# A change to a kernel

A Trainium2 kernel in raw Bass. Each change is traced through the code before it is run; then its result is given, and at the end why.

## The inputs

From the reference program:

~~~python
D_MODEL = 1024
BATCH = 1
SEQ = 256
DEPTH = 1
RET_WIDTH = D_MODEL
RET_HEADS = 8
RET_HEAD_DIM = RET_WIDTH // RET_HEADS
RET_CHUNK = 128
ROPE_BASE = 10000.0
LRU_WIDTH = D_MODEL
LRU_BLOCKS = 8
LRU_BLOCK_DIM = LRU_WIDTH // LRU_BLOCKS
LRU_C = 8.0
CONV_WIDTH = 4
MIX_WIDTH = RET_WIDTH + LRU_WIDTH
IN_SPLITS = (RET_WIDTH, 2 * RET_WIDTH, 3 * RET_WIDTH, 4 * RET_WIDTH, 4 * RET_WIDTH + LRU_WIDTH)
IN_WIDTH = 4 * RET_WIDTH + 2 * LRU_WIDTH
NORM_EPS = 1e-6
DEPTH_2 = 2
CTX_LEN = 256
GRID_W = 64
N_BRANCH = 3
BRANCH_W = D_MODEL // 2
HEAD_DIM = 64
ML_HEADS = 4
ML_HEAD_DIM = BRANCH_W // ML_HEADS
ML_CHUNK = 64
GQA_HEADS = BRANCH_W // HEAD_DIM
GQA_KV_HEADS = 2
GQA_GROUP = GQA_HEADS // GQA_KV_HEADS
NA_HEADS = BRANCH_W // HEAD_DIM
NA_WIN_R = 8
NA_WIN_C = 16
Q_BLOCK = 128
ROPE_THETA = 10000.0
FFN_DIM = ((8 * D_MODEL // 3 + 127) // 128) * 128
CONV_K = 3
EPS = 1e-6
IN_SPLITS_2 = tuple(sum(IN_SIZES[:i + 1]) for i in range(len(IN_SIZES) - 1))
def setup_inputs(seed=0):
    out = dict(first_inputs(seed))
    for name, value in second_inputs(seed + 1).items():
        if name != "x":
            out[name + "_2"] = value
    return out
def setup_inputs(seed=0):
    import zlib
    import numpy as np
    out = dict(_drawn_inputs(seed))
    spreads = {}
    factors = {'conv_b': 2.829,
     'gate_a_b': 34.225,
     'gate_x_b': 23.445,
     'g_post_ffn_2': 2.762,
     'g_ml_out_2': 3.097,
     'g_q_2': 8.0,
     'g_k_2': 8.0,
     'na_rpb_2': 25.557,
     'conv_b_2': 5.458}
    for name, (base, spread) in spreads.items():
        noise = np.random.default_rng([zlib.crc32(name.encode()), seed]).standard_normal(out[name].shape)
        drawn = base * np.exp(spread * noise) if base else spread * noise
        out[name] = jnp.asarray(drawn.astype(out[name].dtype))
    for name, factor in factors.items():
        out[name] = (out[name] * factor).astype(out[name].dtype)
    return out
~~~

## The kernel

This version passes the check below. Parts that the changes do not touch are left out, as marked.

~~~python
from contextlib import ExitStack
import numpy as np
import concourse.bass as bass
from concourse import mybir
F32 = mybir.dt.float32
F32R = mybir.dt.float32r
ACT = mybir.ActivationFunctionType
ALU = mybir.AluOpType
AX = mybir.AxisListType
P = 128
D = 1024
KD = D // P
T = 256
NT = T // P
TT = 2 * T
COLS = 512
KP = 2
# ... lines 18 to 20 left out
MOD_CHUNKS = 6 * D // COLS
EPS = 1e-6
# ... lines 23 to 25 left out
HD = 64
BW = 512
FF = 2816
FB = FF // P
GRID = 64
WIN = 16
LAYERS = 2
# ... lines 33 to 53 left out
def ml_ranges(d, s, first):
    tiles = [t for t in range(first, 4) if ml_allowed(d, s, t)]
# ... lines 56 to 66 left out
def chunk(name, l, first, end, tiles=KD):
    return [(name, l, c, k) for c in range(first, end) for k in range(0, tiles, KP)]
def stream():
# ... lines 70 to 79 left out
    for l in range(LAYERS):
# ... lines 81 to 86 left out
        mods = chunk("w_mod", l + 1, 0, MOD_CHUNKS) if l + 1 < LAYERS else []
        for piece in chunk("w_up", l, 0, FB // 2):
            out += [piece] + mods[:1]
            mods = mods[1:]
# ... lines 91 to 93 left out
def build(nc, wst, x_in, ctx_in, vec_in, tab_in, rot_in, decay_in, gatew_in, rowg_in, gout_in, bias_in, out, plan,
# ... lines 95 to 97 left out
    KB = 1024
    def sb(name, shape, at, dt=F32):
        return nc.alloc_sbuf_tensor_at(name, shape, dt, offset=base + int(at))
    resid = [sb("resid_c", [P, NT, D], 0), sb("resid_x", [P, NT, D], 8 * KB)]
    hT_hi = sb("hT_hi", [P, KD, TT], 16 * KB, F32R)
    hT_lo = sb("hT_lo", [P, KD, TT], 32 * KB, F32R)
# ... lines 104 to 106 left out
    R = 96 * KB
    C = R + 88.0625 * KB
    decay = sb("decay", [P, HEADS, T], 0)
    xT_hi = sb("xT_hi", [P, KD, T], 16 * KB, F32R)
    xT_lo = sb("xT_lo", [P, KD, T], 24 * KB, F32R)
# ... lines 112 to 130 left out
    S = R
    xn = sb("xn", [P, 2 * NT, D], S)
    o_mix = sb("o_mix", [P, 2 * NT, D], S)
# ... lines 134 to 143 left out
    ptmp = sb("ptmp", [P, 4, TT], R + 48.0625 * KB)
# ... lines 145 to 154 left out
    fT_hi = sb("fT_hi", [P, FB, TT], R, F32R)
    fT_lo = sb("fT_lo", [P, FB, TT], R + 44 * KB, F32R)
    o_ffn = sb("o_ffn", [P, 2 * NT, D], 16 * KB)
    at = [C]
    def small(name, shape, dt=F32):
        n = 4 * int(np.prod(shape[1:]))
        t = sb(name, shape, at[0], dt)
        at[0] += (n + 31) // 32 * 32
        return t
# ... lines 164 to 171 left out
    acol = small("acol", [P, 2 * NT, 2, GATE_ROWS])
    scol = small("scol", [P, KD, 2])
    gcol = small("gcol", [P, KD, 2])
    ones = small("ones", [P, 1])
    zero = small("zero", [P, 1])
    ss = small("ss", [P, 64])
    rs = small("rs", [P, 64])
# ... lines 179 to 187 stand in the diff
        return mod_st[:, 0:4 * KD].rearrange("p (k f) -> p k f", f=4)[:, :, j:j + 2]
    def V(name, i=0, n=1):
        return vec[:, VAT[name] + i:VAT[name] + i + n]
    bank = [es.enter_context(nc.psum_tensor(f"bank{b}", [P, 512], F32)) for b in range(8)]
# ... lines 192 to 203 left out
    class Counter:
        def __init__(self, name):
            self.name, self.sem, self.n = name, es.enter_context(nc.semaphore(name)), 0
        def next(self, key):
            self.n += 1
            plan[(self.name, key)] = (self.name, self.n)
            return self.sem, 1
        def at(self, key):
            assert planning or (self.name, key) in plan, (self.name, key)
            name, n = plan.get((self.name, key), (self.name, 1))
            return by_name[name], n
    acol_ready = Counter("acol_ready")
    ak_raw = Counter("ak_raw")
    ak_ready = Counter("ak_ready")
    aq_ready = Counter("aq_ready")
    bias_used = Counter("bias_used")
# ... lines 220 to 227 stand in the diff
    ffn_prod = Counter("ffn_prod")
    ffn_silu = Counter("ffn_silu")
    floor_ready = Counter("floor_ready")
    gate_used = Counter("gate_used")
    h1_ready = Counter("h1_ready")
    hT_hi_ready = Counter("hT_hi_ready")
    hT_ready = Counter("hT_ready")
    hT_tmp_ready = Counter("hT_tmp_ready")
    k_ready = Counter("k_ready")
    lam_ready = Counter("lam_ready")
    lam_scaled = Counter("lam_scaled")
    log_ready = Counter("log_ready")
    lru_a = Counter("lru_a")
    lru_clamped = Counter("lru_clamped")
    lru_e2 = Counter("lru_e2")
    lru_gated = Counter("lru_gated")
    lru_hi = Counter("lru_hi")
    lru_ix = Counter("lru_ix")
    lru_mult = Counter("lru_mult")
    lru_y = Counter("lru_y")
    merged_hi = Counter("merged_hi")
    merged_ready = Counter("merged_ready")
    merged_sum = Counter("merged_sum")
    ml_e = Counter("ml_e")
    ml_exp = Counter("ml_exp")
    ml_root = Counter("ml_root")
    ml_ss = Counter("ml_ss")
    ml_w_ready = Counter("ml_w_ready")
    ml_y = Counter("ml_y")
    mod_c_ready = Counter("mod_c_ready")
    mod_hi_ready = Counter("mod_hi_ready")
    mod_st_ready = Counter("mod_st_ready")
# ... lines 260 to 266 stand in the diff
    qk_root = Counter("qk_root")
    qk_ss = Counter("qk_ss")
    resid_ready = Counter("resid_ready")
    ret_hi = Counter("ret_hi")
    ret_root = Counter("ret_root")
    ret_var = Counter("ret_var")
    ret_y = Counter("ret_y")
    root_ready = Counter("root_ready")
    rows_ready = Counter("rows_ready")
    xT_hi_ready = Counter("xT_hi_ready")
    xT_ready = Counter("xT_ready")
# ... lines 278 to 285 stand in the diff
    pools = {"rot": [0, 1, 2, 3, 4, 5], "acc": [6, 7], "gemm": [0, 1, 2, 3], "side": [4, 5]}
    fills = [0] * 8
    pieces = [0]
    def take(pe, key, pool="rot"):
        b = pools[pool][turn[pool] % len(pools[pool])]
        turn[pool] += 1
        if uses[b]:
            pe.wait_ge(bank_drained[b], uses[b])
        uses[b] += 1
        plan[("bank", key)] = b, uses[b]
        return bank[b]
# ... lines 297 to 301 left out
    def psum(key):
        return bank[plan.get(("bank", key), (0, 1))[0]]
    def filled_at(key):
        kind, b, n, _ = plan.get(("filled", key), ("bank", 0, 1, 0))
        return bank_filled[b] if kind == "bank" else piece_used, n
    def drained_at(key):
        b, n = plan.get(("bank", key), (0, 1))
        return bank_drained[b], n
    class Beside:
        def __init__(self, steps, every=1, skip=0):
# ... lines 312 to 319 left out
    class Steps:
# ... lines 321 to 323 left out
        def next(self):
            return self.tell(self.chain, self.chain.n)
        def tell(self, counter, key):
            inc = counter.next(key)
            self.at = counter.name, counter.n
            return inc
        def drain(self, key):
            b, n = plan.get(("bank", key), (0, 1))
            self.at = f"bank_drained{b}", n
            return bank_drained[b], 1
        def last(self):
            return by_name[self.at[0]], self.at[1]
        def mark(self, counter, key):
            plan[(counter.name, key)] = self.at
    A, W = Steps("act_chain"), Steps("dve_chain")
    with nc.Block() as block:
# ... lines 340 to 355 left out
        def _(pool):
# ... lines 357 to 363 left out
            for s in range(RING):
                split_lo(0, s, True)
            with pool.Fori(1, NPIECES // RING) as i:
                for s in range(RING):
# ... lines 368 to 374 stand in the diff
                    s = pieces[0] % RING
# ... lines 376 to 381 stand in the diff
                        for n, (oc, wc, xcols) in enumerate(subs):
                            for kk in range(KP):
                                k = p * KP + kk
                                for t, (w, x) in enumerate(((w_hi, x_hi), (w_hi, x_lo), (w_lo, x_hi))):
                                    wa, xa = w[:, s, kk, wc], x[:, k, xcols]
                                    st, mv_ = (wa, xa) if weights_stationary else (xa, wa)
                                    mm = pe.matmul(held[key][:, oc], st, mv_, start=(k == 0 and t == 0 and n == 0),
                                                   stop=(k == tiles - 1 and t == 2), skip_group_check=True)
                        if key == banks[-1][0]:
                            mm.then_inc(piece_used, 1)
                            if p == tiles // KP - 1:
                                plan[("filled", key)] = ("piece", 0, pieces[0], pieces[0])
                        elif p == tiles // KP - 1:
                            mm.then_inc(*filled(key))
                        if beside:
                            beside.slot()
                    if steps is not None:
                        next(steps, None)
            def blocks_T(key, n, x, xs):
                nt = xs.stop - xs.start
# ... lines 402 to 416 stand in the diff
                    for _ in range(idle):
                        yield
                    if p == 0:
                        ps = take(pe, key, "acc")
# ... lines 421 to 433 left out
            def mod_turn(l, c):
                pe.wait_ge(*drained_at(("mod", l, c)))
# ... lines 436 to 441 left out
            for t in range(NT):
                pe.wait_ge(*xn_ready.at(("b1", t)))
            for g in range(KD // 2):
                ps = take(pe, ("xT", g))
                for j in range(2):
                    for t in range(NT):
                        mm = pe.transpose(ps[:, j * T + t * P:j * T + (t + 1) * P],
# ... lines 449 to 455 stand in the diff
                ps = take(pe, ("gate", n))
                pe.matmul(ps[:, 0:T], gatew[:, 0, n, :], xc[:, n, :], start=True, stop=True)
                mm = pe.matmul(ps[:, T:2 * T], gatew[:, 1, n, :], xc[:, n, :], start=True, stop=True)
                mm.then_inc(*filled(("gate", n)))
            def every_third():
                for c in range(MODS_IN):
                    for _ in mod_chunk(0, c, 12 // MODS_IN - 1):
# ... lines 463 to 469 stand in the diff
                if c % (12 // MODS_IN) == 0 and c:
                    mod_turn(0, c // (12 // MODS_IN) - 1)
                if 4 <= c < 8:
                    gate(2 * (c - 4))
                    gate(2 * (c - 4) + 1)
            def ret_scores(h):
                pe.wait_ge(*q_ready.at(h // 2))
                pe.wait_ge(*k_ready.at(h // 2))
# ... lines 478 to 480 left out
                mm.then_inc(*filled(("rs", h)))
            def ret_out(h):
                pe.wait_ge(*drained_at(("rs", h)))
# ... lines 484 to 508 left out
            pe.wait_ge(*lru_y.at(HEADS - 1))
            pe.wait_ge(*drained_at(("ry", HEADS - 1)))
            for c in range(2):
                gemm_tok(("out", c), [0, 1], mix_hi, mix_lo, tiles=2 * KD)
            def next_mods(l):
                if l < LAYERS:
                    for c in range(MOD_CHUNKS):
# ... lines 516 to 539 stand in the diff
                every = slice(0, TT)
                tts = list(range(4))
                q_tts = [2, 3] if last else tts
                qs = slice(T, TT) if last else every
                sets = [1] if last else [0, 1]
                q0 = q_tts[0] * P
                norm_T(l, "mix", tts)
                def turn_heads():
                    for t in q_tts:
                        pe.wait_ge(*aq_ready.at((l, t)))
# ... lines 550 to 554 left out
                    for t in tts:
                        pe.wait_ge(*ak_ready.at((l, t)))
# ... lines 557 to 561 left out
                def attention(kind, q_, k_, v_, prob):
# ... lines 563 to 581 left out
                    def a_out(u):
# ... lines 583 to 595 left out
                        else:
                            mm.then_inc(*probT_used.next((kind, l, h, t)))
# ... lines 598 to 606 left out
                banks = [((("kv", l), g), [(slice(j * T, (j + 1) * T), slice(0, T),
                                           slice((2 * g + j) * P, (2 * g + j + 1) * P)) for j in range(2)])
                         for g in range(2)]
                outs = [(key, take(pe, key), subs, False) for key, subs in banks]
                gkey = ("gates", l)
                outs.append((gkey, take(pe, gkey), [(every, slice(T, T + P), every)], True))
                for p in range(KD // KP):
                    s = pieces[0] % RING
# ... lines 615 to 620 stand in the diff
                                k = p * KP + kk
                                for t, (w, x) in enumerate(((w_hi, hT_hi), (w_hi, hT_lo), (w_lo, hT_hi))):
                                    wa, xa = w[:, s, kk, wc], x[:, k, xcols]
                                    st, mv_ = (wa, xa) if stationary else (xa, wa)
# ... lines 625 to 686 left out
                def merge(b, beside=None):
                    for half in range(2):
                        gemm_T(("zg", l, b, half), qs, hT_hi, hT_lo, beside=beside)
                        if half == 0:
                            if b == 0:
                                turn_mlstm()
                            pe.wait_ge(*yT_ready.at((l, b)))
                        gemm_T(("br", l, b, half), qs, yT_hi, yT_lo, tiles=BW // P, beside=beside)
                def turn_mlstm():
                    pe.wait_ge(*ml_y.at(l))
                    for h in range(MH):
                        ps = take(pe, ("my", l, h), "side")
                        for t in q_tts:
                            mm = pe.transpose(ps[:, t * P:(t + 1) * P], ptmp[:, t, h * P:(h + 1) * P], ident)
                        mm.then_inc(*filled(("my", l, h)))
                na = Beside(attention("na", nqT, nkT, nv, nprob), NA_EVERY, NA_SKIP if last else 2 * NA_SKIP)
                merge(0, na)
# ... lines 704 to 717 stand in the diff
                    for _ in mods:
# ... lines 719 to 728 stand in the diff
            a = nc.scalar
            def split_hi(upto):
                while hi_done[0] < min(upto, NPIECES):
# ... lines 732 to 735 left out
                    a.activation(w_hi[:, p % RING].rearrange("p k n -> p (k n)"), w_raw[:, p % RING, :],
                                 ACT.Copy).then_inc(hi_ready, 1)
                    hi_done[0] += 1
            def ahead(key):
                split_hi(plan.get(("filled", key), (0, 0, 0, 0))[3] + RING - 1)
# ... lines 741 to 821 left out
            for h in range(HEADS + 2):
# ... lines 823 to 834 left out
                if h >= 1:
                    ahead(("ry", h - 1))
                    act.wait_ge(*filled_at(("ry", h - 1)))
                    a.activation(mix_hi[:, h - 1, :], psum(("ry", h - 1))[:, 0:T], ACT.Copy)\
                        .then_inc(*A.tell(ret_hi, h - 1))
            act.dma_start(gout_row[:], gout_in).then_inc(gout_loaded, 16)
            act.dma_start(resid[0][:], ctx_in).then_inc(ctx_loaded, 16)
            ahead((("out", 1), 1))
            for t in range(NT):
                act.wait_ge(*h1_ready.at(t))
                a.activation(v1[:, t, :], resid[1][:, t, :], ACT.Square, accum_out=ss[:, t:t + 1]).then_inc(*A.next())
            act.wait_ge(*A.last())
            a.activation(ss[:, 2:4], ss[:, 0:2], ACT.Copy, scale=1.0 / D, bias=EPS).then_inc(*A.next())
            act.wait_ge(*A.last())
            a.activation(rs[:, 0:2], ss[:, 2:4], ACT.Sqrt).then_inc(*A.tell(root_ready, "b1out"))
            def norm(l, which, tts):
                for t in tts:
                    if (l, which) == (0, "mix") and t < 2:
# ... lines 853 to 883 stand in the diff
                q_tts = [2, 3] if last else tts
                t0 = q_tts[0] * P
                nq = TT - t0
                norm(l, "mix", tts)
                def slots(keys, evacuate, tiles=KD, beside=None):
                    for p in range(tiles // KP):
# ... lines 890 to 909 left out
                def attention(kind, q_, prob):
                    units = [(h, t) for h in range(AH) for t in q_tts]
                    n = len(units)
                    def exponential(u):
# ... lines 914 to 922 left out
                        a.activation(prob[:, u % 4, 0:nk], psum((kind, "s", l, h, t))[:, 0:nk], ACT.Exp,
                                     bias=att[:, u % 4, 0:1], accum_out=att[:, u % 4, 1:2])\
# ... lines 925 to 939 left out
                    def output(u):
                        h, t = units[u]
                        if h % 2 == 1 and t == q_tts[-1]:
                            key = (kind, "o", l, h // 2)
                            ahead(key)
                            act.wait_ge(*filled_at(key))
                            a.activation(q_[:, h // 2, t0:TT], psum(key)[:, t0:TT], ACT.Copy).then_inc(*A.drain(key))
# ... lines 947 to 1034 left out
                def merge(b, beside=None):
                    per = 512 // nq
                    for half in range(2):
# ... lines 1038 to 1049 left out
                        if half == 1 and b < 2:
# ... lines 1051 to 1055 left out
                            for j in range(4):
                                a.activation(yT_hi[:, j, t0:TT], (gqT, nqT)[b][:, j, t0:TT], ACT.Copy)\
                                    .then_inc(*A.tell(yT_hi_ready, (l, b + 1, j)))
                na = Beside(attention("na", nqT, nprob), NA_EVERY, NA_SKIP if last else 2 * NA_SKIP)
                merge(0, na)
                merge(1, na)
                merge(2)
                for k in range(KD):
# ... lines 1064 to 1079 stand in the diff
                    for g in range(4 // per):
                        key = (("up", l, c), g)
                        ahead(key)
                        act.wait_ge(*filled_at(key))
                        if c and g == 0:
                            act.wait_ge(*fT_ready.at((l, c - 1)))
                        for j in range(per):
                            q = g * per + j
                            blk = 2 * c + q % 2 + (FB if q >= 2 else 0)
                            a.activation(conv[:, q, t0:TT], psum(key)[:, j * nq:(j + 1) * nq], ACT.Identity,
                                         scale=V(f"ffn_w{l}", 2 * FB + blk), bias=V(f"ffn_b{l}", blk))\
                                .then_inc(*(A.tell(conv_mid, (l, c, g)) if j == per - 1 else A.next()))
                    if not last:
                        mod_rows(l + 1, c)
                        if c == FB // 2 - 1:
                            mod_rows(l + 1, MOD_CHUNKS - 1)
                    act.wait_ge(*conv_done.at((l, c)))
                    a.activation(conv[:, 2:4, t0:TT], conv[:, 2:4, t0:TT], ACT.Silu).then_inc(*A.tell(ffn_silu, (l, c)))
# ... lines 1098 to 1112 stand in the diff
            act.wait_ge(out_stored, 16)
        @block.vector
        def _(dve):
# ... lines 1116 to 1121 stand in the diff
            v.reciprocal(rs[:, 2:4], rs[:, 0:2]).then_inc(*W.next())
            dve.wait_ge(*W.last())
            for t in range(NT):
                v.tensor_scalar(xn1[:, t, :], resid[1][:, t, :], rs[:, 2 + t:3 + t], None, ALU.mult)\
                    .then_inc(*W.tell(xn_ready, ("b1", t)))
            dve.wait_ge(*mod_hi_ready.at(0))
            v.tensor_tensor(mod_cols_of(2), mod_c[:], mod_cols_of(0).bitcast(F32), ALU.subtract)\
                .then_inc(*W.tell(mod_st_ready, 0))
            dve.wait_ge(*lam_ready.at(0))
            v.tensor_scalar(lam[:, 3, :], V("lambda", 0, HEADS), -1.0, 0.0, ALU.mult, ALU.max).then_inc(*W.next())
            dve.wait_ge(*W.last())
            v.tensor_tensor(lam[:, 2, :], lam[:, 2, :], lam[:, 3, :], ALU.add).then_inc(*W.next())
            dve.wait_ge(*W.last())
            v.tensor_scalar(lam[:, 0, :], lam[:, 2, :], -8.0, None, ALU.mult).then_inc(*W.next())
            v.tensor_scalar(lam[:, 1, :], lam[:, 2, :], -16.0, None, ALU.mult).then_inc(*W.tell(lam_scaled, 0))
            for g in range(KD // 2):
                dve.wait_ge(*xT_hi_ready.at(g))
# ... lines 1139 to 1265 left out
            dve.wait_ge(*root_ready.at("b1out"))
            v.reciprocal(rs[:, 2:4], rs[:, 0:2]).then_inc(*W.next())
# ... lines 1268 to 1270 left out
            for t in range(NT):
                v.scalar_tensor_tensor(resid[1][:, t, :], resid[1][:, t, :], rs[:, 2 + t:3 + t], gout_row[:],
                                       ALU.mult, ALU.mult).then_inc(*W.tell(resid_ready, (0, "mix", 2 + t)))
            def norm(l, which, tts):
                o = 0 if which == "mix" else 3
                pre = V(f"g_pre_{which}{l}", 0, KD)
                dve.wait_ge(*W.last())
                v.tensor_scalar(scol[:], modT[:, l, 8 * (o + 1):8 * (o + 2), :], 1.0, None, ALU.add).then_inc(*W.next())
                dve.wait_ge(*W.last())
# ... lines 1280 to 1293 stand in the diff
                    dve.wait_ge(*filled_at(key))
                    if k >= 4:
                        dve.wait_ge(*hT_hi_ready.at((l, which, k - 4)))
                    parts = [(1, T, TT)] if t0 else [(0, 0, T), (1, T, TT)]
                    for n, (s, u0, u1) in enumerate(parts):
                        v.tensor_scalar(ptmp[:, k % 4, u0:u1], psum(key)[:, u0:u1], scol[:, k, 1 - s:2 - s],
                                        modT[:, l, 8 * o + k, 1 - s:2 - s], ALU.mult, ALU.add)\
                            .then_inc(*(W.drain(key) if n == len(parts) - 1 else W.next()))
                    W.mark(hT_tmp_ready, (l, which, k))
                    if k:
                        norm_lo(l, which, k - 1, t0)
                norm_lo(l, which, KD - 1, t0)
            def norm_lo(l, which, k, t0):
# ... lines 1307 to 1352 stand in the diff
                q_tts = [2, 3] if last else tts
                t0 = q_tts[0] * P
                nq = TT - t0
                sets = [1] if last else [0, 1]
                G = GATE_ROWS
                norm(l, "mix", tts)
                dve.wait_ge(*log_ready.at(l))
# ... lines 1360 to 1594 left out
                def merge(b, beside=None):
                    per = 512 // nq
                    banks = 4 // per
# ... lines 1598 to 1617 left out
                def branch(b, half, g, per):
                    key = (("br", l, b, half), g)
                    dve.wait_ge(*filled_at(key))
                    dve.wait_ge(*drained_at((("zg", l, b, half), g)))
# ... lines 1622 to 1624 left out
                    if b == 0:
                        v.tensor_tensor(m, ps, gate, ALU.mult).then_inc(*W.drain(key))
                        W.mark(gate_used, (l, b, half, g))
                    else:
                        v.tensor_tensor(gate, ps, gate, ALU.mult).then_inc(*W.drain(key))
                        dve.wait_ge(*W.last())
                        v.tensor_tensor(m, m, gate, ALU.add).then_inc(*W.tell(gate_used, (l, b, half, g)))
                na = Beside(attention("na", nprob), NA_EVERY, NA_SKIP if last else 2 * NA_SKIP)
                merge(0, na)
                merge(1, na)
                merge(2)
# ... lines 1636 to 1643 stand in the diff
                    for g in range(4 // per):
                        key = (("up", l, c), g)
                        dve.wait_ge(*conv_mid.at((l, c, g)))
                        for tap in (0, 2):
                            if tap == 2:
                                dve.wait_ge(*W.last())
                            for j in range(per):
# ... lines 1651 to 1655 left out
                                v.scalar_tensor_tensor(dst, src, V(f"ffn_w{l}", tap * 2 * FB + blk), dst, ALU.mult, ALU.add)\
                                    .then_inc(*(W.drain(key) if tap == 2 and j == per - 1 else W.next()))
                            W.mark(conv_done, (l, c))
                    dve.wait_ge(*ffn_silu.at((l, c)))
                    v.tensor_tensor(conv[:, 0:2, t0:TT], conv[:, 0:2, t0:TT], conv[:, 2:4, t0:TT], ALU.mult)\
                        .then_inc(*W.tell(ffn_prod, (l, c)))
                    if not last and c:
                        mod_cols(l + 1, c - 1)
                    dve.wait_ge(*fT_hi_ready.at((l, c)))
                    v.tensor_tensor(fT_lo[:, 2 * c:2 * c + 2, t0:TT], conv[:, 0:2, t0:TT],
                                    fT_hi[:, 2 * c:2 * c + 2, t0:TT].bitcast(F32), ALU.subtract)\
                        .then_inc(*W.tell(fT_ready, (l, c)))
# ... lines 1668 to 1674 stand in the diff
    cols = np.asarray(cols)
    block = np.where(cols >= 0, w[:, np.maximum(cols, 0)], np.zeros((), w.dtype))
    return block.reshape(-1, KP, P, COLS).transpose(0, 2, 1, 3).reshape(-1, P, KP * COLS)
def chunk_columns(name, c):
    r = np.arange
    if name == "w_in":
        first = [8, 9, 10, 11, 0, 1, 2, 3, 4, 5, 6, 7][c]
        return r(first * COLS, (first + 1) * COLS)
    if name == "w_in_2":
# ... lines 1684 to 1693 left out
        if c < 9:
            first = [None, aq, mq, mk, mv, mo, nq, nq + BW, nq + 2 * BW][c]
# ... lines 1696 to 1738 left out
def shape_tables():
# ... lines 1740 to 1748 left out
    half = HD // 2
# ... lines 1750 to 1812 left out
~~~

## The check

Each version is built for the chip and then run in the instruction-level simulator with its race detector on. The run must end, and the outputs must be finite and agree with the reference within bounds. A version can fail by a data race, a semaphore race, a deadlock, NaN or inf, wrong values, a read of memory that it has not written, or a refusal by the build. The simulator fills memory that was never written with NaN and refuses most reads of bytes that still belong to an earlier tile. The race detector takes semaphore waits and drains, with what follows from them, as order. Queue order serves between TensorE's matmuls and transposes, except in the row-tile case below; on another engine it does not order a compute instruction's write after an earlier compute instruction's read, whatever the distance. It also counts as data races, when nothing orders them, two engines on one PSUM bank and 32-partition quadrant, reads included; two matmuls from different row tiles of one tiling mode into one bank and quadrant; and two Pool instructions in which different Q7 cores both read or both write the same 16 partitions, the cores being counted from each operand's start partition. A wait on an engine's compute instruction covers its earlier compute instructions. Most reads of SBUF or PSUM bytes last written under another tensor's name are refused, padding included.

## Change 1, to the kernel above

~~~diff
--- before.py
+++ after.py
@@ -179,9 +179,13 @@
     att = small("att", [P, 4, 4])
     lam = small("lam", [P, 4, HEADS])
     bnst = small("bnst", [P, 4, 8])
-    diag = sb("diag", [P, 2, P], R + 86.5 * KB)
+    eps = small("eps", [P, 1])
     rows_at = at[0]
     rows = small("rows", [P, 5, TT])
+    gain_mix = sb("gain_mix", [P, 2, D], R + 56.0625 * KB)
+    gain_ffn = sb("gain_ffn", [P, 2, D], rows_at)
+    junk_mix = sb("junk_mix", [P, 4, COLS], R + 48.0625 * KB)
+    junk_ffn = sb("junk_ffn", [P, 4, COLS], 32 * KB)
     conv = sb("conv", [P, 4, TT], rows_at)
     ident = tab[:, TAT["ident"]:TAT["ident"] + P]
     def mod_cols_of(j):
@@ -220,8 +224,6 @@
     conv_done = Counter("conv_done")
     conv_mid = Counter("conv_mid")
     conv_ready = Counter("conv_ready")
-    diag_ready = Counter("diag_ready")
-    diag_used = Counter("diag_used")
     exp_done = Counter("exp_done")
     fT_hi_ready = Counter("fT_hi_ready")
     fT_ready = Counter("fT_ready")
@@ -260,7 +262,6 @@
     neg_max = Counter("neg_max")
     post_ms = Counter("post_ms")
     post_root = Counter("post_root")
-    post_ss = Counter("post_ss")
     probT_used = Counter("probT_used")
     prob_ready = Counter("prob_ready")
     q_ready = Counter("q_ready")
@@ -278,8 +279,13 @@
     xn_ready = Counter("xn_ready")
     yT_hi_ready = Counter("yT_hi_ready")
     yT_ready = Counter("yT_ready")
+    gcol_ready = Counter("gcol_ready")
+    gain_ready = Counter("gain_ready")
+    stat_ready = Counter("stat_ready")
+    recip_ready = Counter("recip_ready")
+    xn_odd_ready = Counter("xn_odd_ready")
     zo_ready = Counter("zo_ready")
-    by_name = {c.name: c.sem for c in (acol_ready, ak_raw, ak_ready, aq_ready, bias_used, conv_done, conv_mid, conv_ready, diag_ready, diag_used, exp_done, fT_hi_ready, fT_ready, ffn_prod, ffn_silu, floor_ready, gate_used, h1_ready, hT_hi_ready, hT_ready, hT_tmp_ready, k_ready, lam_ready, lam_scaled, log_ready, lru_a, lru_clamped, lru_e2, lru_gated, lru_hi, lru_ix, lru_mult, lru_y, merged_hi, merged_ready, merged_sum, ml_e, ml_exp, ml_root, ml_ss, ml_w_ready, ml_y, mod_c_ready, mod_hi_ready, mod_st_ready, neg_max, post_ms, post_root, post_ss, probT_used, prob_ready, q_ready, qk_root, qk_ss, resid_ready, ret_hi, ret_root, ret_var, ret_y, root_ready, rows_ready, xT_hi_ready, xT_ready, xn_ready, yT_hi_ready, yT_ready, zo_ready)}
+    by_name = {c.name: c.sem for c in (acol_ready, ak_raw, ak_ready, aq_ready, bias_used, conv_done, conv_mid, conv_ready, exp_done, fT_hi_ready, fT_ready, ffn_prod, ffn_silu, floor_ready, gate_used, h1_ready, hT_hi_ready, hT_ready, hT_tmp_ready, k_ready, lam_ready, lam_scaled, log_ready, lru_a, lru_clamped, lru_e2, lru_gated, lru_hi, lru_ix, lru_mult, lru_y, merged_hi, merged_ready, merged_sum, ml_e, ml_exp, ml_root, ml_ss, ml_w_ready, ml_y, mod_c_ready, mod_hi_ready, mod_st_ready, neg_max, post_ms, post_root, probT_used, prob_ready, q_ready, qk_root, qk_ss, resid_ready, ret_hi, ret_root, ret_var, ret_y, root_ready, rows_ready, xT_hi_ready, xT_ready, xn_ready, yT_hi_ready, yT_ready, gcol_ready, gain_ready, stat_ready, recip_ready, xn_odd_ready, zo_ready)}
     by_name.update({f"bank_drained{b}": bank_drained[b] for b in range(8)})
     uses = [0] * 8
     turn = {"rot": 0, "acc": 0, "gemm": 0, "side": 0}
@@ -368,7 +374,7 @@
                     split_lo(i, s, False)
         @block.tensor
         def _(pe):
-            def gemm(banks, tiles, x_hi, x_lo, weights_stationary, beside=None, steps=None):
+            def gemm(banks, tiles, x_hi, x_lo, weights_stationary, beside=None, steps=None, inputs=None):
                 pool = "gemm" if beside else "rot"
                 held = {}
                 for p in range(tiles // KP):
@@ -376,6 +382,8 @@
                     pe.wait_ge(hi_ready, pieces[0] + 1)
                     pe.wait_ge(lo_ready, pieces[0] + 1)
                     pieces[0] += 1
+                    if inputs is not None:
+                        pe.wait_ge(*inputs(p))
                     for key, subs in banks:
                         if p == 0:
                             held[key] = take(pe, key, pool)
@@ -402,15 +410,15 @@
                 per = 512 // nt
                 return [((key, g), [(slice(j * nt, (j + 1) * nt), slice((g * per + j) * P, (g * per + j + 1) * P), xs)
                                     for j in range(per)]) for g in range(n // per)]
-            def gemm_T(key, xs, x_hi, x_lo, n=4, tiles=KD, beside=None, steps=None):
-                gemm(blocks_T(key, n, None, xs), tiles, x_hi, x_lo, True, beside, steps)
-            def gemm_tok(key, tts, x_hi, x_lo, tiles=KD, cols=COLS, at=0, beside=None, steps=None):
+            def gemm_T(key, xs, x_hi, x_lo, n=4, tiles=KD, **more):
+                gemm(blocks_T(key, n, None, xs), tiles, x_hi, x_lo, True, **more)
+            def gemm_tok(key, tts, x_hi, x_lo, tiles=KD, cols=COLS, at=0, **more):
                 per = 512 // cols
                 banks = []
                 for g in range(len(tts) // per):
                     banks.append(((key, g), [(slice(j * cols, (j + 1) * cols), slice(at, at + cols),
                                               slice(tts[g * per + j] * P, (tts[g * per + j] + 1) * P)) for j in range(per)]))
-                gemm(banks, tiles, x_hi, x_lo, False, beside, steps)
+                gemm(banks, tiles, x_hi, x_lo, False, **more)
             def mod_chunk(l, c, idle=0):
                 key = ("mod", l, c)
                 for p in range(KD // KP):
@@ -449,7 +457,6 @@
                                           xn1[:, t, (2 * g + j) * P:(2 * g + j + 1) * P], ident)
                 mm.then_inc(*filled(("xT", g)))
             xs = slice(0, T)
-            pe.wait_ge(*xT_ready.at(KD // 2 - 1))
             pe.wait_ge(*mod_st_ready.at(0))
             def gate(n):
                 pe.wait_ge(*conv_ready.at(n))
@@ -463,7 +470,9 @@
                         yield
             mods = every_third()
             for c in range(12):
-                if c < 8:
+                if c == 0:
+                    gemm_T(("in", c), xs, xT_hi, xT_lo, steps=mods, inputs=xT_ready.at)
+                elif c < 8:
                     gemm_T(("in", c), xs, xT_hi, xT_lo, steps=mods)
                 else:
                     gemm_tok(("in", c), [0, 1], xT_hi, xT_lo, steps=mods)
@@ -516,24 +525,23 @@
                         yield from mod_chunk(l, c)
             def norm_T(l, which, tts):
                 for t in tts:
-                    pe.wait_ge(*xn_ready.at((l, which, t)))
+                    pe.wait_ge(*(xn_odd_ready if t % 2 else xn_ready).at((l, which, t)))
                 for k in range(KD):
                     ps = take(pe, ("nT", l, which, k))
                     for t in tts:
                         mm = pe.transpose(ps[:, t * P:(t + 1) * P], xn[:, t, k * P:(k + 1) * P], ident)
                     mm.then_inc(*filled(("nT", l, which, k)))
-                pe.wait_ge(*hT_ready.at((l, which, KD - 1)))
+            def normed(l, which):
+                return lambda p: hT_ready.at((l, which, KP * p + KP - 1))
             def spread(l, which, sets):
+                pe.wait_ge(*gcol_ready.at((l, which)))
                 for s in sets:
                     for half in range(2):
-                        ps = take(pe, ("spread", l, which, s, half))
+                        ps = take(pe, ("spread", l, which, s, half), "acc")
                         for j in range(4):
                             k = half * 4 + j
-                            pe.wait_ge(*diag_ready.at((l, which, s, k)))
-                            mm = pe.matmul(ps[:, j * P:(j + 1) * P], ones[:, 0:1].to_broadcast([P, P]),
-                                           diag[:, k % 2, :], start=True, stop=True)
-                            if j < 3:
-                                mm.then_inc(*diag_used.next((l, which, s, k)))
+                            mm = pe.matmul(ps[:, j * P:(j + 1) * P], gcol[:, k, 1 - s:2 - s].to_broadcast([P, P]),
+                                           ident, start=True, stop=True)
                         mm.then_inc(*filled(("spread", l, which, s, half)))
             for l in range(LAYERS):
                 last = l == LAYERS - 1
@@ -615,6 +623,7 @@
                     pe.wait_ge(hi_ready, pieces[0] + 1)
                     pe.wait_ge(lo_ready, pieces[0] + 1)
                     pieces[0] += 1
+                    pe.wait_ge(*normed(l, "mix")(p))
                     for key, ps, subs, stationary in outs:
                         for n, (oc, wc, xcols) in enumerate(subs):
                             for kk in range(KP):
@@ -704,14 +713,15 @@
                 merge(1, na)
                 na.finish()
                 merge(2)
-                pe.wait_ge(*merged_ready.at(l))
                 for c in range(2):
-                    gemm_tok(("wo", l, c), q_tts, hT_hi, hT_lo)
-                spread(l, "mix", sets)
+                    gemm_tok(("wo", l, c), q_tts, hT_hi, hT_lo,
+                             inputs=None if c else lambda p, l=l: merged_ready.at((l, KP * p + KP - 1)))
+                    if c == 0:
+                        spread(l, "mix", sets)
                 norm_T(l, "ffn", q_tts)
                 mods = next_mods(l + 1)
                 for c in range(FB // 2):
-                    gemm_T(("up", l, c), qs, hT_hi, hT_lo, steps=mods)
+                    gemm_T(("up", l, c), qs, hT_hi, hT_lo, steps=mods, inputs=None if c else normed(l, "ffn"))
                     if not last and c:
                         mod_turn(l + 1, c - 1)
                 if not last:
@@ -719,10 +729,11 @@
                         pass
                     mod_turn(l + 1, MOD_CHUNKS - 2)
                     mod_turn(l + 1, MOD_CHUNKS - 1)
-                pe.wait_ge(*fT_ready.at((l, FB // 2 - 1)))
                 for c in range(2):
-                    gemm_tok(("down", l, c), q_tts, fT_hi, fT_lo, tiles=FB)
-                spread(l, "ffn", sets)
+                    gemm_tok(("down", l, c), q_tts, fT_hi, fT_lo, tiles=FB,
+                             inputs=None if c else lambda p, l=l: fT_ready.at((l, p)))
+                    if c == 0:
+                        spread(l, "ffn", sets)
         hi_done = [0]
         @block.scalar
         def _(act):
@@ -853,31 +864,49 @@
                         act.wait_ge(ctx_loaded, 16)
                     else:
                         act.wait_ge(*resid_ready.at((l, which, t)))
-                    a.activation(xn[:, t, :], resid[t // 2][:, t % 2, :], ACT.Square, accum_out=ss[:, t:t + 1])\
-                        .then_inc(*A.next())
-                act.wait_ge(*A.last())
-                lo_, hi_ = tts[0], tts[-1] + 1
-                a.activation(ss[:, 4 + lo_:4 + hi_], ss[:, lo_:hi_], ACT.Copy, scale=1.0 / D, bias=EPS).then_inc(*A.next())
-                act.wait_ge(*A.last())
-                a.activation(rs[:, lo_:hi_], ss[:, 4 + lo_:4 + hi_], ACT.Sqrt).then_inc(*A.tell(root_ready, (l, which)))
+                    a.activation(xn[:, t, :], resid[t // 2][:, t % 2, :], ACT.Square, accum_out=ss[:, 56 + t:57 + t]).then_inc(*A.next())
+                    if t % 2:
+                        act.wait_ge(*A.last())
+                        a.activation(rs[:, 55 + t:57 + t], ss[:, 55 + t:57 + t], ACT.Sqrt, scale=1.0 / D, bias=eps[:])\
+                            .then_inc(*A.tell(root_ready, (l, which, t)))
+                for t in tts:
+                    if t % 2:
+                        act.wait_ge(*recip_ready.at((l, which, t)))
+                        a.activation(xn[:, t, :], resid[t // 2][:, t % 2, :], ACT.Copy, scale=ss[:, 4 + t:5 + t])\
+                            .then_inc(*A.tell(xn_odd_ready, (l, which, t)))
                 t0 = tts[0] * P
                 for k in range(KD):
                     ahead(("nT", l, which, k))
                     act.wait_ge(*hT_tmp_ready.at((l, which, k)))
-                    a.activation(hT_hi[:, k, t0:TT], ptmp[:, k % 4, t0:TT], ACT.Copy)\
-                        .then_inc(*A.tell(hT_hi_ready, (l, which, k)))
-            def post(l, which, tts, o):
-                for t in tts:
-                    for half in range(2):
-                        a.activation(conv[:, half, :], o[:, t, half * COLS:(half + 1) * COLS], ACT.Square,
-                                     accum_out=ss[:, 8 + 2 * t + half:9 + 2 * t + half]).then_inc(*A.next())
-                    act.wait_ge(*A.last())
-                lo_, hi_ = tts[0], tts[-1] + 1
-                a.activation(ss[:, 16 + 2 * lo_:16 + 2 * hi_], ss[:, 8 + 2 * lo_:8 + 2 * hi_], ACT.Copy, scale=1.0 / D,
-                             bias=EPS / 2).then_inc(*A.tell(post_ss, (l, which)))
-                act.wait_ge(*post_ms.at((l, which)))
-                a.activation(rs[:, 4 + lo_:4 + hi_], ss[:, 24 + lo_:24 + hi_], ACT.Sqrt)\
-                    .then_inc(*A.tell(post_root, (l, which)))
+                    a.activation(hT_hi[:, k, t0:TT], ptmp[:, k % 4, t0:TT], ACT.Copy).then_inc(*A.tell(hT_hi_ready, (l, which, k)))
+            def output(l, which, w, tts, o, junk, gains):
+                for c in range(2):
+                    for g, t in enumerate(tts):
+                        key = ((w, l, c), g)
+                        ahead(key)
+                        act.wait_ge(*filled_at(key))
+                        if c == 0:
+                            if which == "mix" and g == 0:
+                                act.wait_ge(*merged_ready.at((l, KD - 1)))
+                            a.activation(o[:, t, 0:COLS], psum(key)[:], ACT.Copy).then_inc(*A.next())
+                        act.wait_ge(*A.last())
+                        a.activation(junk[:, t, :], psum(key)[:], ACT.Square, accum_out=ss[:, 8 + 2 * t + c:9 + 2 * t + c])\
+                            .then_inc(*(A.tell(stat_ready, (l, which, t)) if c else A.drain(key)))
+                        if c and t % 2:
+                            act.wait_ge(*post_ms.at((l, which, t)))
+                            a.activation(rs[:, 3 + t:5 + t], ss[:, 23 + t:25 + t], ACT.Sqrt, scale=1.0 / D, bias=eps[:])\
+                                .then_inc(*A.tell(post_root, (l, which, t)))
+                    if c == 0:
+                        if which == "ffn":
+                            act.wait_ge(*fT_ready.at((l, FB // 2 - 1)))
+                        for s in sorted({t // 2 for t in tts}):
+                            for half in range(2):
+                                key = ("spread", l, which, s, half)
+                                ahead(key)
+                                act.wait_ge(*filled_at(key))
+                                a.activation(gains[:, s, half * COLS:(half + 1) * COLS], psum(key)[:], ACT.Copy)\
+                                    .then_inc(*A.drain(key))
+                        A.mark(gain_ready, (l, which))
             for l in range(LAYERS):
                 last = l == LAYERS - 1
                 tts = list(range(4))
@@ -1064,16 +1093,7 @@
                     ahead((("br", l, 2, 1), 4 // (512 // nq) - 1))
                     act.wait_ge(*merged_sum.at((l, k // 4)))
                     a.activation(hT_hi[:, k, t0:TT], merged[:, k, t0:TT], ACT.Copy).then_inc(*A.tell(merged_hi, (l, k)))
-                for c in range(2):
-                    for g, t in enumerate(q_tts):
-                        key = (("wo", l, c), g)
-                        ahead(key)
-                        act.wait_ge(*filled_at(key))
-                        if c == 0 and g == 0:
-                            act.wait_ge(*merged_ready.at(l))
-                        a.activation(o_mix[:, t, c * COLS:(c + 1) * COLS], psum(key)[:], ACT.Copy).then_inc(*A.drain(key))
-                act.wait_ge(*A.last())
-                post(l, "mix", q_tts, o_mix)
+                output(l, "mix", "wo", q_tts, o_mix, junk_mix, gain_mix)
                 norm(l, "ffn", q_tts)
                 per = 512 // nq
                 for c in range(FB // 2):
@@ -1098,15 +1118,7 @@
                     act.wait_ge(*ffn_prod.at((l, c)))
                     a.activation(fT_hi[:, 2 * c:2 * c + 2, t0:TT], conv[:, 0:2, t0:TT], ACT.Copy)\
                         .then_inc(*A.tell(fT_hi_ready, (l, c)))
-                for c in range(2):
-                    for g, t in enumerate(q_tts):
-                        key = (("down", l, c), g)
-                        ahead(key)
-                        act.wait_ge(*filled_at(key))
-                        a.activation(o_ffn[:, t, c * COLS:(c + 1) * COLS], psum(key)[:], ACT.Copy).then_inc(*A.drain(key))
-                act.wait_ge(*A.last())
-                act.wait_ge(*fT_ready.at((l, FB // 2 - 1)))
-                post(l, "ffn", q_tts, o_ffn)
+                output(l, "ffn", "down", q_tts, o_ffn, junk_ffn, gain_ffn)
             for t in range(2, 4):
                 act.wait_ge(*resid_ready.at((LAYERS, "mix", t)))
             act.dma_start(out, resid[1][:]).then_inc(out_stored, 16)
@@ -1116,6 +1128,7 @@
             v = nc.vector
             v.memset(ones[:], 1.0).then_inc(*W.next())
             v.memset(zero[:], 0.0).then_inc(*W.next())
+            v.memset(eps[:], EPS).then_inc(*W.next())
             v.memset(mod_st[:, 4 * KD:].bitcast(F32), 0.0).then_inc(*W.next())
             v.memset(xlT[:, :, 0:3], 0.0).then_inc(*W.next())
             dve.wait_ge(*root_ready.at("b1"))
@@ -1280,14 +1293,13 @@
                 v.tensor_tensor(scol[:], scol[:], pre.unsqueeze(2).to_broadcast([P, KD, 2]), ALU.mult).then_inc(*W.next())
                 g_post = V(f"g_post_{which}{l}", 0, KD)
                 v.tensor_tensor(gcol[:], modT[:, l, 8 * (o + 2):8 * (o + 3), :], g_post.unsqueeze(2).to_broadcast([P, KD, 2]),
-                                ALU.mult).then_inc(*W.next())
-                dve.wait_ge(*root_ready.at((l, which)))
-                lo_, hi_ = tts[0], tts[-1] + 1
-                v.reciprocal(ss[:, lo_:hi_], rs[:, lo_:hi_]).then_inc(*W.next())
-                dve.wait_ge(*W.last())
-                for t in tts:
-                    v.tensor_scalar(xn[:, t, :], resid[t // 2][:, t % 2, :], ss[:, t:t + 1], None, ALU.mult)\
-                        .then_inc(*W.tell(xn_ready, (l, which, t)))
+                                ALU.mult).then_inc(*W.tell(gcol_ready, (l, which)))
+                for t in tts[1::2]:
+                    dve.wait_ge(*root_ready.at((l, which, t)))
+                    v.reciprocal(ss[:, 3 + t:5 + t], rs[:, 55 + t:57 + t]).then_inc(*W.tell(recip_ready, (l, which, t)))
+                    dve.wait_ge(*W.last())
+                    v.tensor_scalar(xn[:, t - 1, :], resid[t // 2][:, 0, :], ss[:, 3 + t:4 + t], None, ALU.mult)\
+                        .then_inc(*W.tell(xn_ready, (l, which, t - 1)))
                 t0 = tts[0] * P
                 for k in range(KD):
                     key = ("nT", l, which, k)
@@ -1307,46 +1319,27 @@
                 dve.wait_ge(*hT_hi_ready.at((l, which, k)))
                 v.tensor_tensor(hT_lo[:, k, t0:TT], ptmp[:, k % 4, t0:TT], hT_hi[:, k, t0:TT].bitcast(F32), ALU.subtract)\
                     .then_inc(*W.tell(hT_ready, (l, which, k)))
-            def post(l, which, tts, o, nxt):
-                dve.wait_ge(*post_ss.at((l, which)))
-                lo_, hi_ = tts[0], tts[-1] + 1
-                pr = ss[:, 16 + 2 * lo_:16 + 2 * hi_].rearrange("p (t h) -> p t h", h=2)
-                v.tensor_tensor(ss[:, 24 + lo_:24 + hi_], pr[:, :, 0], pr[:, :, 1], ALU.add)\
-                    .then_inc(*W.tell(post_ms, (l, which)))
-                sets = [1] if lo_ >= 2 else [0, 1]
-                n = 0
-                first = True
-                for s in sets:
-                    for k in range(KD):
-                        if n >= 2:
-                            ps_, pk = (s, k - 2) if k >= 2 else (s - 1, KD - 2 + k)
-                            if pk % 4 == 3:
-                                dve.wait_ge(*filled_at(("spread", l, which, ps_, pk // 4)))
-                            else:
-                                dve.wait_ge(*diag_used.at((l, which, ps_, pk)))
-                        v.tensor_scalar(diag[:, k % 2, :], ident, gcol[:, k, 1 - s:2 - s], None, ALU.mult)\
-                            .then_inc(*W.tell(diag_ready, (l, which, s, k)))
-                        n += 1
-                    if first:
-                        dve.wait_ge(*post_root.at((l, which)))
-                        v.reciprocal(rs[:, lo_:hi_], rs[:, 4 + lo_:4 + hi_]).then_inc(*W.next())
-                        dve.wait_ge(*W.last())
-                        first = False
-                    for half in range(2):
-                        key = ("spread", l, which, s, half)
-                        dve.wait_ge(*filled_at(key))
-                        cols = slice(half * COLS, (half + 1) * COLS)
-                        for j in range(NT):
-                            t = 2 * s + j
-                            v.scalar_tensor_tensor(o[:, t, cols], o[:, t, cols], rs[:, t:t + 1], psum(key)[:],
-                                                   ALU.mult, ALU.mult)\
-                                .then_inc(*(W.drain(key) if j == NT - 1 else W.next()))
+            def post(l, which, w, tts, o, gains, nxt):
+                dve.wait_ge(*gain_ready.at((l, which)))
+                for g, t in enumerate(tts):
+                    dve.wait_ge(*drained_at(((w, l, 0), g)))
+                    v.tensor_tensor(o[:, t, 0:COLS], o[:, t, 0:COLS], gains[:, t // 2, 0:COLS], ALU.mult).then_inc(*W.next())
+                for g, t in enumerate(tts):
+                    key = ((w, l, 1), g)
+                    dve.wait_ge(*stat_ready.at((l, which, t)))
+                    v.tensor_tensor(o[:, t, COLS:D], psum(key)[:], gains[:, t // 2, COLS:D], ALU.mult).then_inc(*W.drain(key))
+                    if t % 2 == 0:
+                        continue
+                    sums = ss[:, 6 + 2 * t:10 + 2 * t].rearrange("p (t h) -> p t h", h=2)
+                    v.tensor_tensor(ss[:, 23 + t:25 + t], sums[:, :, 0], sums[:, :, 1], ALU.add)\
+                        .then_inc(*W.tell(post_ms, (l, which, t)))
+                    dve.wait_ge(*post_root.at((l, which, t)))
+                    v.reciprocal(ss[:, 27 + t:29 + t], rs[:, 3 + t:5 + t]).then_inc(*W.next())
                     dve.wait_ge(*W.last())
                     for j in range(NT):
-                        t = 2 * s + j
-                        v.tensor_tensor(resid[s][:, j, :], resid[s][:, j, :], o[:, t, :], ALU.add)\
-                            .then_inc(*W.tell(resid_ready, (*nxt, t)))
-                dve.wait_ge(*W.last())
+                        r = resid[t // 2][:, j, :]
+                        v.scalar_tensor_tensor(r, o[:, t - 1 + j, :], ss[:, 27 + t + j:28 + t + j], r, ALU.mult, ALU.add)\
+                            .then_inc(*W.tell(resid_ready, (*nxt, t - 1 + j)))
             for l in range(LAYERS):
                 last = l == LAYERS - 1
                 tts = list(range(4))
@@ -1636,8 +1629,8 @@
                 for k in range(KD):
                     dve.wait_ge(*merged_hi.at((l, k)))
                     v.tensor_tensor(hT_lo[:, k, t0:TT], merged[:, k, t0:TT], hT_hi[:, k, t0:TT].bitcast(F32), ALU.subtract)\
-                        .then_inc(*(W.tell(merged_ready, l) if k == KD - 1 else W.next()))
-                post(l, "mix", q_tts, o_mix, (l, "ffn"))
+                        .then_inc(*W.tell(merged_ready, (l, k)))
+                post(l, "mix", "wo", q_tts, o_mix, gain_mix, (l, "ffn"))
                 norm(l, "ffn", q_tts)
                 per = 512 // nq
                 for c in range(FB // 2):
@@ -1668,7 +1661,7 @@
                 if not last:
                     mod_cols(l + 1, MOD_CHUNKS - 2)
                     mod_cols(l + 1, MOD_CHUNKS - 1)
-                post(l, "ffn", q_tts, o_ffn, (l + 1, "mix"))
+                post(l, "ffn", "down", q_tts, o_ffn, gain_ffn, (l + 1, "mix"))
     es.close()
 def pieces_of(w, cols):
     w = np.asarray(w)
~~~

### Trace

**Step 1, the hunks.**
1. Tensors: `diag` goes, `eps` [P,1] comes. `gain_mix` takes R+56.0625 KB, `gain_ffn` takes `rows_at`, `junk_mix` R+48.0625 KB and `junk_ffn` 32 KB, 8 KB each.
2. Counters: three go (`diag_ready`, `diag_used`, `post_ss`). Five come.
3. `gemm` gets `inputs`, a wait per piece. `gemm_T` and `gemm_tok` pass keywords on.
4. The first b1 gemm waits `xT_ready` per piece.
5. `norm_T` waits `xn_odd_ready` for odd t and loses its `hT_ready` wait. `spread` uses `gcol` as stationary, `ident` as moving, banks from "acc".
6. The kv, wo, up and down gemms get per-piece waits. `spread` moves between c=0 and c=1.
7. ACT: `norm` is reworked by pairs, and `output` replaces copy plus `post`.
8. DVE: `eps` memset, `norm` by pairs, new `post`, `merged_ready` per k.

**Step 2, does each piece wait cover its operand?** KP=2. Piece p reads k=2p and 2p+1. `normed` waits key 2p+1: p=0 gives 1, p=2 gives 5, p=3 gives 7. `merged_ready.at((l, KP * p + KP - 1))` has the same indices, and DVE now tells every k. For down, FB=22 gives p=0..10. `fT_ready` (l,c), c=0..10, covers blocks 2c and 2c+1, which match. Each lo write follows its hi counterpart, because DVE waits `fT_hi_ready`, `merged_hi` or `hT_hi_ready` first. For xT, transpose group g holds k=2g and 2g+1, so key p fits. The line telling `xT_ready` for g<3 is left out; the visible loop runs `for g in range(KD // 2)`.

Later gemms (up c≥1, wo c=1, down c=1) follow p=3 or p=10 of c=0 on the same queue, so they are covered. The kv loop waits `normed(l, "mix")(p)`. Lines 598 to 606 before it are partly left out; `chunk_columns` lists None at c=0, agreeing with kv and gates being first.

**Step 3, spread values.** Is the product the same? out[m,n] = sum over k of gcol[k]·ident[k,n] = gcol[n], on every m. Index `1 - s` is what `diag` used. Four `start=True` matmuls in one bank write disjoint columns; a clear takes bits, not data, and nothing accumulates, as the Trainium skill's PSUM page states. `pe.wait_ge(*gcol_ready.at((l, which)))` gives the read after write. Is `gcol` overwritten too early? `norm(l,"ffn")` on DVE runs after `post`, which waits `gain_ready`; `A.mark` ties that to ACT's last spread drain, itself after `filled_at`. The PE reads are done.

**Step 4, banks and progress.** Layer 0: wo c=0 takes four rot banks, then spread takes 6, 7, 6, 7. The third take waits ACT's drain of the first. ACT reaches it after the four c=0 squares, which need only filled banks and `merged_ready(KD-1)`. `merged_ready` comes from DVE before `post`. In the ffn case ACT also waits `fT_ready(10)`, again before `post` on DVE. wo c=1 takes four more rot banks, waiting only on c=0 drains. On ACT, `ahead(key)` precedes each filled wait, so high halves are supplied. At c=1, t=1 ACT waits `post_ms(1)`; DVE needs `stat_ready` 0 and 1 and `gain_ready`, all issued earlier. No cycle.

**Step 5, PSUM sharing.** At c=1 both ACT (Square) and DVE (multiply by gains) read one bank. DVE waits `stat_ready` (l,which,t), told by exactly that Square, before its read. DVE alone drains: one increment per use. At c=0 ACT's Copy is followed by `act.wait_ge(*A.last())`, then the draining Square, so the drain covers both. DVE waits `drained_at(((w, l, 0), g))` before changing `o[:, t, 0:COLS]`. DVE's multiply has one PSUM input, which is legal.

**Step 6, gain_mix and junk_mix.** `junk_mix` lies exactly on `ptmp`. Its last mixing readers seen are the `turn_mlstm` transposes in merge(0); ACT waits `merged_ready(KD-1)` before the first `output` write. The later `ptmp` writes in norm follow DVE's `stat_ready` waits, hence follow the junk writes. `gain_mix`, R+56.0625 to R+64.0625 KB, clears `o_mix` (R to R+16 KB). It overlaps `fT_lo` (R+44 to R+88 KB), written by DVE itself. Queue order would not order that write after the read, but `dve.wait_ge(*W.last())` opening `norm` covers the gain reads. Other tenants there stand in left-out lines, consumed before merging ends as far as printed.

**Step 7, gain_ffn and junk_ffn.** `gain_ffn` covers `conv`. Conv is last read by the `fT_lo` subtraction of c=10, and ACT waits `fT_ready.at((l, FB // 2 - 1))` before writing gains. `junk_ffn` covers part of `hT_lo`, whose readers are the up matmuls. TensorE matmuls complete in order, so a filled down bank shows them done. In layer 1 `rows` and the hT writes depend on norm, after `post`. Each name is rewritten before it is read.

**Step 8, statistic columns.** Norm: squares in `ss[56..59]`; Sqrt for t=1 reads 56:58, for t=3 58:60, into the same `rs` columns. Reciprocals go to `ss` 4:6 and 6:8. DVE takes column 3+t for the even tile, ACT 4+t for the odd. Post: partials for t=1 are 8..11 and for t=3 12..15, equal to `6+2t:10+2t`. Sums go to 24..27, roots to `rs` 4..7, reciprocals to `ss` 28..31, and j=0,1 pick 28 and 29. In `post` the last layer has only t=3 as odd tile, with mates 2 and 3. Each mean square now gets one EPS. Uses of `ss[56..59]` in left-out lines cannot be judged.

**Step 9, same-engine order.** ACT's Sqrt follows `act.wait_ge(*A.last())`. Its scaled Copy into `xn[t]` waits `recip_ready`, which follows `root_ready`, which follows the Square into those bytes. DVE's even tile follows the same root. In `post`, `dve.wait_ge(*W.last())` after the reciprocal covers the products into `o`. The removed closing wait has its counterpart at norm's start, and after the last layer ACT waits `resid_ready`. `xn` aliases `o_mix`: ACT's Square of tile t waits the resid_ready of the instruction that read `o[:, t]`; DVE's own write is behind `W.last()`.

**Step 10, operands and the rest.** `eps` is memset at DVE's start, long before the first ACT use, which lies behind many DVE waits. ACT's per-partition scale and bias are supported by the Trainium skill's ScalarE page, for Copy's scale too as the general form is stated. `small` grows 32 bytes and no total can be formed. No printed line still uses the removed counters, and `gain_ready` is only marked, never incremented, by design of `mark`.

**Step 11, weighing.** No fault was followed to a failure. The riskiest new access is ACT writing `gain_ffn` over `conv`, closed by the `fT_ready` wait at c=0; next is DVE reading the c=1 bank, closed by `stat_ready`. Remaining doubt lies in left-out tenants and in the `xT_ready` keys. The forecast is a pass.

Verdict before the run: it passes the check (chance of passing: 87 in 100).

### Result

The version passed the check.

## Why change 1 passed

A near version failed with a data race:

~~~text
RaceCondition: Single-core race (core 0)
WRITE(rs_118) without proper synchronization with prior op READ(rs_118) which is DVE instruction #228, but this WRITE is only synchronized with DVE instructions through #227.
Prior Instruction I-15385 : DVE Reciprocal wait:S[root_ready]>=2 out=[dt.float32@rs_118_set+2:[[64, 128], [1, 2]]] in=[dt.float32@rs_118_set:[[64, 128], [1, 2]]]  update:S[dve_chain]++1
Current Instruction I-12317 : ACT Activation wait:S[act_chain]>=22 out=[dt.float32@rs_118_set:[[64, 128], [1, 2]]] in=[dt.float32@ss_117_set:[[64, 128], [1, 2]], dt.float32@eps_122_set:[[1, 128], [1, 1]], 0.0009765625, 0] func=ActivationFunctionType.Sqrt  update:S[root_ready]++1
~~~

From that version to this one:

~~~diff
--- before.py
+++ after.py
@@ -865,8 +865,8 @@
                     else:
                         act.wait_ge(*resid_ready.at((l, which, t)))
-                    a.activation(xn[:, t, :], resid[t // 2][:, t % 2, :], ACT.Square, accum_out=ss[:, t:t + 1]).then_inc(*A.next())
+                    a.activation(xn[:, t, :], resid[t // 2][:, t % 2, :], ACT.Square, accum_out=ss[:, 56 + t:57 + t]).then_inc(*A.next())
                     if t % 2:
                         act.wait_ge(*A.last())
-                        a.activation(rs[:, t - 1:t + 1], ss[:, t - 1:t + 1], ACT.Sqrt, scale=1.0 / D, bias=eps[:])\
+                        a.activation(rs[:, 55 + t:57 + t], ss[:, 55 + t:57 + t], ACT.Sqrt, scale=1.0 / D, bias=eps[:])\
                             .then_inc(*A.tell(root_ready, (l, which, t)))
                 for t in tts:
@@ -1297,5 +1297,5 @@
                 for t in tts[1::2]:
                     dve.wait_ge(*root_ready.at((l, which, t)))
-                    v.reciprocal(ss[:, 3 + t:5 + t], rs[:, t - 1:t + 1]).then_inc(*W.tell(recip_ready, (l, which, t)))
+                    v.reciprocal(ss[:, 3 + t:5 + t], rs[:, 55 + t:57 + t]).then_inc(*W.tell(recip_ready, (l, which, t)))
                     dve.wait_ge(*W.last())
                     v.tensor_scalar(xn[:, t - 1, :], resid[t // 2][:, 0, :], ss[:, 3 + t:4 + t], None, ALU.mult)\
~~~

The weakest place is the first pair of the norm at layer 0, "mix". For t < 2, ACT waits only `act.wait_ge(ctx_loaded, 16)`, and the new per-pair Sqrt at t=1 comes before the `resid_ready` wait of t=2. Nothing there orders it after DVE's b1out `v.reciprocal(rs[:, 2:4], rs[:, 0:2])`.

The near version's Sqrt wrote `rs[:, t - 1:t + 1]`, which is `rs[:, 0:2]` at t=1. The message names that pair: I-15385, the DVE Reciprocal that reads `rs_118_set` behind `root_ready>=2`, and I-12317, the ACT Sqrt with scale 0.0009765625 (1/1024) that writes the same two columns. The write was synchronized only through DVE #227, while the read is #228.

In the version that passed, the Sqrt writes `rs[:, 55 + t:57 + t]`, which is columns 56:58 at t=1. The b1out read of 0:2 is never overwritten by it.

The kernel before the change also wrote `rs[:, lo_:hi_]` from column 0, but after the whole tile loop. Its wait for `resid_ready` of t=2 covered the reciprocal, which DVE issued earlier. The per-pair split removed that cover. The deciding rule, that a write needs a wait covering an earlier read on another engine, comes from the stated check and the message.

On a chip. No chip run of this version is shown, and a pass in the simulator leaves that open.

The trace in hindsight. The pass was forecast without the risk that mattered. Step 8 recounts columns 56:58 and 58:60 correctly but never asks why they moved from 0:4, or what orders the early Sqrt after the b1out reciprocal.

Step 9 says "ACT's Square of tile t waits the resid_ready of the instruction that read `o[:, t]`". That is untrue for layer 0, "mix", t=0 and 1, where the wait is `ctx_loaded`; this is the branch behind the near version's race.

Step 11 therefore ranks `gain_ffn` first and leaves out the statistic columns.

Step 4 says that wo c=1 takes four more rot banks "waiting only on c=0 drains". The rot pool has six banks and c=0 took four of them, so two of the four waits are on drains from before wo; this slip does not change the result.

Steps 2, 6 and 8 rested partly on left-out lines. The run settles, for this check, the `xT_ready` keys, the unseen tenants under `gain_mix`, and any other use of `ss[56..59]`.

To carry over. When a statistic over all tiles is split per pair, list the waits that the first pair no longer passes, and check each scratch column it writes against earlier readers on the other engine.
